# A change to a kernel

A Trainium2 kernel in Tile. Each change is traced through the code before it is run; then its result is given, and at the end why.

## The inputs

From the reference program:

~~~python
D_MODEL = 1024
BATCH = 1
SEQ = 512
DEPTH = 1
PLE_DIM = 256
N_HEADS = 8
HEAD_DIM = 64
N_KV_HEADS = 2
HEADS_PER_GROUP = N_HEADS // N_KV_HEADS
L_CMP = 32
D_STRIDE = 16
CMP_HIDDEN = 256
L_SLC = 64
N_SEL = 16
WINDOW = 512
Q_BLOCK = 128
N_BUCKETS = 32
MAX_EXACT = N_BUCKETS // 2
MAX_DISTANCE = 128
D_CONV = D_MODEL // 2
CONV_WIDTH = 31
D_FF = 2816
FFN_CONV_WIDTH = 3
EPS = 1e-6
NEG = -1e30
FORCE = 1e4
N_CONV_IN = 2 * D_CONV
N_Q = N_HEADS * HEAD_DIM
N_KV = 6 * N_KV_HEADS * HEAD_DIM
N_NSA_GATE = 3 * N_HEADS
N_MERGE = 2 * D_MODEL
N_IN = N_CONV_IN + N_Q + N_KV + N_NSA_GATE + N_MERGE
kernel_name = "hybrid_conformer_nsa_gated_block"
_first_inputs = setup_inputs
_narrow_inputs = setup_inputs
~~~

The reference program's inputs, by name, type and shape:

~~~text
x: float32 [1, 512, 1024]
p: float32 [1, 1, 512, 256]
rel_bias: float32 [32, 8]
norm_mix: float32 [1, 1024]
w_in: float32 [1, 1024, 4376]
conv_dw_w: float32 [1, 31, 512]
conv_dw_b: float32 [1, 512]
conv_ln_g: float32 [1, 512]
conv_ln_b: float32 [1, 512]
w_conv_out: float32 [1, 512, 1024]
cmp_pe_k: float32 [1, 32, 64]
cmp_pe_v: float32 [1, 32, 64]
w_ck1: float32 [1, 2048, 256]
w_ck2: float32 [1, 256, 64]
w_cv1: float32 [1, 2048, 256]
w_cv2: float32 [1, 256, 64]
w_attn_out: float32 [1, 512, 1024]
w_out: float32 [1, 1024, 1024]
norm_ffn: float32 [1, 1024]
w_up: float32 [1, 1024, 5632]
ffn_dw_w: float32 [1, 3, 5632]
ffn_dw_b: float32 [1, 5632]
w_down: float32 [1, 2816, 1024]
norm_ple: float32 [1, 1024]
w_ple_gate: float32 [1, 1024, 1024]
w_ple: float32 [1, 256, 1024]
norm_final: float32 [1024]
~~~

## The kernel

This version passes the check below. Parts that the changes do not touch are left out, as marked.

~~~python
import math
from contextlib import ExitStack
import numpy as np
import concourse.bass as bass
import concourse.tile as tile
from concourse import mybir
from concourse._compat import with_exitstack
F32 = mybir.dt.float32
F32R = mybir.dt.float32r
AF = mybir.ActivationFunctionType
ALU = mybir.AluOpType
AX = mybir.AxisListType
P = 128
S = 512
D = 1024
NT = S // P
KC = D // P
NH = 8
DH = 64
NG = 2
HPG = 4
NCMP = 31
L_CMP = 32
D_CONV = 512
CONV_W = 31
D_FF = 2816
NF = D_FF // P
PLE = 256
EPS = 1e-6
BIG = 1e30
ACT_SCALED = ((2,), (0,), (0, 1), (0, 1, 2))
N_BEFORE = 21
LATE = 2
PARTS = 2
X_AT = 6
CMP_AT = 9
Z_NAMES = "01cv2kKA3BCD"
SCORE_AT = {1: ((0, 1, 2, 3),), 2: ((0, 1), (2, 3)), 3: ((0, 1), (2,), (3,)), 4: ((0, 1), (2,), (3,), ())}
SCALE_AT = {1: ((0, 1, 2, 3),), 2: ((0, 1, 2, 3), ()), 3: ((0, 1), (2, 3), ()), 4: ((0, 2), (1, 3), (), ())}
CAT_WAIT = 1
TAPS_Z = (0.63, 0.63, 0.63, 0.63, 0.63, 0.63, 0.63, 0.63, 0.63, 0.63, 0.63, 0.71, 0.63, 0.63, 0.63, 0.63, 0.72, 0.72, 0.64, 0.7, 0.7, 0.7, 0.7, 0.7)
TAIL = (0, 0.41, 0.03, 0.41, 0.72, 0.86, 0.86, 0.72, 0.34, 0.36, 1.24, 0.86, 1.0, 0.86, 0.86, 0.86, 0.86, 0.86)
FILL = (2.0, 2.08, 2.08, 2.08, 2.08, 1.76, 1.8, 2.08, 1.29, 2.42, 2.42, 2.42, 2.42, 2.05, 2.09, 2.29, 1.86, 2.09)
N_STEPS = (1, 2, 3, 4)
ORDER = [(t, g, b) for t in (3, 2, 1, 0) for g in range(NG) for b in range(2)]
TAPS = (0.53, 0.94, 0.94, 0.94, 0.94, 0.9, 0.9, 0.9, 0.9, 2.1, 1.57, 2.63, 2.1, 0.7, 0.7, 0.7, 0.7, 0.74)
WARM = 3
WJ = 528
VL = 656
C_U = 0
C_Q = 1024
C_KV = 1536
C_NG = 2304
C_MG = 2328
def _t5_bucket(n):
    n = np.maximum(n, 0)
    nf = np.maximum(n, 16).astype(np.float32)
    large = 16 + (np.log(nf / np.float32(16)) / np.float32(math.log(8.0)) * np.float32(16)).astype(np.int32)
    return np.where(n < 16, n, np.minimum(large, 31))
def _constants():
    i = np.arange(VL)
    dist = 511 - i
    neg_onehot = np.zeros((33, VL), np.float32)
    bucket = np.where(dist >= 0, _t5_bucket(dist), 32)
    neg_onehot[bucket, i] = -1.0
    ident = np.eye(P, dtype=np.float32)
    cmask = (np.arange(P)[:, None] >= 16 * np.arange(8)[None, :] + 31).astype(np.float32)
    return neg_onehot, np.ascontiguousarray(np.concatenate([ident, cmask], axis=1))
@with_exitstack
def block_kernel(ctx: ExitStack, tc: tile.TileContext, x, p, rel_bias, norm_mix, w_in, conv_dw_w, conv_dw_b,
# ... lines 71 to 74 left out
    pool = lambda name, bufs, **kw: ctx.enter_context(tc.tile_pool(name=name, bufs=bufs, **kw))
    cst = pool("cst", 1)
    sb = pool("sb", 1)
    psum = pool("psum", 1, space=bass.MemoryType.PSUM)
    dram = pool("dram", 1, space=bass.MemoryType.DRAM)
    PHASE_TAGS = (("A", "B", "VV", "W", "accX", "aT", "oT"),
                  ("x2", "hf", "ppT", "ple", "tt", "second", "gain"))
    phases = [tc.tile_pool(name=name, bufs=1, reuse_waits="tile") for name in ("mixers", "channels")]
    phase = [phases[0].__enter__(), None]
    def next_phase():
        phases[0].__exit__(None, None, None)
        phase[:] = None, ctx.enter_context(phases[1])
    ctx.enter_context(tc.manual_schedule())
    def ps(shape=(P, 512)):
        return psum.tile(list(shape), F32, name="ps", tag="ps", bufs=8)
    def work(name, shape, dtype=F32, tag=None, bufs=1):
        tag = tag or name
        home = next((p_ for p_, tags in zip(phase, PHASE_TAGS) if tag in tags), sb)
        return home.tile(list(shape), dtype, name=name, tag=tag, bufs=bufs)
    def f32(ap):
        return ap.bitcast(F32)
    def hi_of(dst, src, scale=1.0):
        nc.scalar.activation(dst, src, AF.Copy, scale=scale)
    def lo_of(dst, src, hi, engine=nc.vector):
        engine.tensor_tensor(dst, src, f32(hi), op=ALU.subtract)
    def cols(w, k0, nk, c0, n):
        return w[k0 * P:(k0 + nk) * P, c0:c0 + n].rearrange("(k p) n -> p k n", p=P)
    def mm_w(o, hl, j, cs, a_hi, a_lo, start, stop):
        nc.tensor.matmul(o, hl[:, 0, j, cs], a_hi, start=start, stop=False)
        nc.tensor.matmul(o, hl[:, 0, j, cs], a_lo, start=False, stop=False)
        nc.tensor.matmul(o, hl[:, 1, j, cs], a_hi, start=False, stop=stop)
    def mm_block(o, hl, j0, a, start):
        for k in range(4):
            nc.tensor.matmul(o, hl[:, 0, j0 + k, :], a[:, 0, k, :], start=start and k == 0, stop=False, skip_group_check=True)
            nc.tensor.matmul(o, hl[:, 0, j0 + k, :], a[:, 1, k, :], start=False, stop=False, skip_group_check=True)
            nc.tensor.matmul(o, hl[:, 1, j0 + k, :], a[:, 0, k, :], start=False, stop=k == 3, skip_group_check=True)
    def mm_a(o, a_hi, a_lo, w_hi, w_lo, start, stop):
        nc.tensor.matmul(o, a_hi, w_hi, start=start, stop=False)
        nc.tensor.matmul(o, a_hi, w_lo, start=False, stop=False)
        nc.tensor.matmul(o, a_lo, w_hi, start=False, stop=stop)
    pieces = []
    def z_piece(c0):
        pieces.append((("z", c0), [cols(w_in, 0, KC, c0, P)], KC, P, "whl"))
    def cmp_piece(kv, q):
        pieces.append((("cmp", kv, q), [cols((w_ck1, w_cv1)[kv], 4 * q, 4, 0, 256)], 4, 256, None))
    ple = {}
    def rows_pieces(name, w, ks):
        for n in range(2):
            for i in range(0, len(ks), 2):
                nk = len(ks[i:i + 2])
                pieces.append(((name, n, ks[i]), [cols(w, ks[i], nk, 512 * n, 512)], nk, 512, "whl"))
    def ple_piece(n):
        pieces.append((("ple", n), [cols(w_ple, 0, 2, 512 * n, 512)], 2, 512, "whl"))
    def glu_pieces(c):
        return [C_U + D_CONV + c * P, C_U + c * P]
# ... lines 130 to 132 left out
    Z_ORDER = [c0 for name in Z_NAMES for c0 in by_name[name]] + [C_MG + m * P for m in range(16)]
    CMP_AFTER = CMP_AT
# ... lines 135 to 138 left out
    MIX_ORDER = tuple((name, m2) for name in ("co", "ao") for m2 in range(4))
    for name, m2 in MIX_ORDER:
        w = w_conv_out if name == "co" else w_attn_out
        pieces.append(((name, m2), [cols(w, 0, 4, 256 * m2, 256)], 4, 256, "whl"))
    rows_pieces("out", w_out, list(range(KC)))
    def up_raw(f):
        pieces.append((("11raw", f), [cols(w_up, 0, KC, f * P, P)], KC, P, "first"))
        pieces.append((("22raw", f), [cols(w_up, 0, KC, (NF + f) * P, P)], KC, P, "second"))
    def up_sums(*names):
        for name, f in names:
            pieces.append(((name, f), None, 4 if name == "22" else KC, P, "add" if name in ("a", "b") else "sum"))
    FFN_GROUPS = ((0, 7), (7, 14), (14, NF))
    DOWN_IN = {f1 + 1: (f0, f1) for f0, f1 in FFN_GROUPS if f1 < NF}
    up_raw(0)
    up_sums(("a", 0), ("b", 0))
    up_raw(1)
    ple_piece(0)
    up_sums(("11", 0), ("11", 1), ("t12", 0), ("a", 1), ("t12", 1), ("b", 1), ("t34", 0), ("22", 0))
    for f in range(1, NF):
        if f + 1 < NF:
            up_raw(f + 1)
            up_sums(("a", f + 1), ("b", f + 1))
        if f + 2 < NF:
            up_sums(("11", f + 1))
        if f in DOWN_IN:
            f0, f1 = DOWN_IN[f]
            rows_pieces("down%d" % f0, w_down, list(range(f0, f1)))
        up_sums(("t34", f))
        if f + 2 < NF:
            up_sums(("t12", f + 1))
        if f + 2 == NF:
            up_sums(("11", f + 1))
        up_sums(("22", f))
        if f + 2 == NF:
            up_sums(("t12", f + 1))
    rows_pieces("down%d" % FFN_GROUPS[-1][0], w_down, list(range(*FFN_GROUPS[-1])))
    ple_piece(1)
    rows_pieces("gate", w_ple_gate, list(range(KC)))
    CUT = 4
    class Stream:
        limit, parts = CUT, 1
        adds = 2
        dmas = cuts = taken = raws = wholes = seconds = hls = call = 0
        def __init__(self):
            self.raw, self.hl, self.asked, self.stages = {}, {}, {}, []
            self.block, self.sums = {}, {}
        def pump(self, force=False, most=9):
            most += self.cuts
            while self.stages:
                self.work()
            while self.cuts < min(self.dmas, most) and (force or self.asked[self.cuts] < self.call):
                i = self.cuts
                key, _, a, b, tag = pieces[i]
                if tag in ("first", "second"):
                    self.blocks(key[1], self.raw[i], tag)
                elif tag == "add":
                    if self.stages or not self.adds:
                        break
                    self.adds -= 1
                    self.add(*key)
                elif tag == "sum":
                    src, at = self.sums[key]
                    if self.hls >= self.limit or self.call < at:
                        break
                    hl = work("whl", (P, 2, a, b), F32R, tag="whl", bufs=CUT)
                    self.hl[i] = hl
                    self.cut(hl, src, a)
                    self.hls += 1
                    self.seconds -= key[0] == "22"
                    self.raws -= key[0] == "11"
                elif tag is not None:
                    if tag == "whl" and self.hls >= self.limit:
                        break
                    hl = work("whl", (P, 2, a, b), F32R, tag=tag, bufs=CUT if tag == "whl" else 1)
                    self.hl[i] = hl
                    self.cut(hl, self.raw[i], a)
                    self.hls += tag == "whl"
                    self.raws -= key != ("ple", 0)
                self.cuts += 1
            while self.dmas < len(pieces):
                i = self.dmas
                key, srcs, a, b, tag = pieces[i]
                if tag in ("sum", "add"):
                    self.asked[i] = self.call
                    self.dmas += 1
                    continue
                if key == ("ple", 0):
                    ple[0] = work("ple", (P, NT, 512))
                    raw = ple[0][:, 2:4, :]
                else:
                    n, home, most = self.raws, "wraw", 2
                    if tag is None:
                        n, home = self.wholes, "pT"
                    elif tag == "second":
                        n, home = self.seconds, "second"
                        if key[1] > 2:
                            home, most = "pT" if key[1] % 2 else "second", 3
                    if n == most:
                        break
                    raw = work("wraw", (P, a, b), tag=home, bufs=2)
                    self.raws += tag not in (None, "second")
                c = 0
                for src in srcs:
                    n = src.shape[-1]
                    nc.sync.dma_start(raw[:, :, c:c + n], src)
                    c += n
                self.raw[i], self.asked[i] = raw, self.call
                self.seconds += tag == "second"
                self.wholes += tag is None
                self.dmas += 1
            self.call += 1
        def blocks(self, f, raw, tag):
            for name, j in zip(("11", "21") if tag == "first" else ("12", "22"), (0, 4)):
                self.block[name, f] = raw[:, j:j + 4]
            if tag == "first":
                self.sums["11", f] = raw, self.call
            else:
                self.sums["22", f] = raw[:, 4:8], self.call
        def add(self, name, f):
            to = work("tt", (P, KC, P), tag="tt", bufs=3)
            at = lambda name: self.block[name, f]
            sub = lambda to, x_, y_: nc.gpsimd.tensor_tensor(to, x_, y_, op=ALU.subtract)
            if name == "a":
                t1, t2 = to[:, 0:4], to[:, 4:8]
                self.block["t2", f] = t2
                sub(t1, at("12"), at("11"))
                sub(t2, at("22"), t1)
                self.sums["t12", f] = to, self.call + 1
            else:
                sub(to[:, 4:8], at("21"), at("t2"))
                sub(to[:, 0:4], at("22"), at("12"))
                self.sums["t34", f] = to, self.call + 1
        def cut(self, hl, raw, a, engine=nc.vector):
            n = self.parts
            ks = [slice(a * j // n, a * (j + 1) // n) for j in range(n)]
            for j in range(n + 1):
                def stage(j=j):
                    if j < n:
                        hi_of(hl[:, 0, ks[j]], raw[:, ks[j]])
                    if j:
                        lo_of(hl[:, 1, ks[j - 1]], raw[:, ks[j - 1]], hl[:, 0, ks[j - 1]], engine)
                self.stages.append(stage)
            self.work()
        def work(self):
            if self.stages:
                self.stages.pop(0)()
        def take(self, *key):
            while pieces[self.taken][4] in ("first", "second", "add"):
                self.taken += 1
            i = self.taken
            assert pieces[i][0] == key, (pieces[i][0], key)
            if i >= self.cuts - 2:
                while self.stages:
                    self.work()
            self.taken += 1
            for _ in range(9):
                if self.cuts <= i:
                    self.pump(force=True)
                    while self.stages:
                        self.work()
            return self.hl[i] if pieces[i][4] is not None else self.raw[i]
        def done(self):
            self.hls -= 1
        def done_raw(self):
            self.wholes -= 1
    st = Stream()
    x_rows = x.rearrange("(t p) d -> t p d", p=P)
    xt = []
    def load_x(t):
        xt.append(work("xin", (P, D), tag="act", bufs=8))
        nc.sync.dma_start(xt[t], x_rows[t])
    def load_gain(g):
        gb = work("gain", (P, D), tag="gain") if phase[1] else work("gain", (P, D), tag="oT", bufs=2)
        nc.sync.dma_start(gb, bass.AP(tensor=g.tensor, offset=g.offset, ap=[[0, P], [1, D]]))
        return gb[:, 0:512], gb[:, 512:D]
    VNG = ((0, 3), (3, 3), (6, 2))
    vraw = work("vraw", (P, KC, 280), tag="B", bufs=2)
    def load_vng(k0, nk):
        nc.sync.dma_start(vraw[:, k0:k0 + nk, 0:P], cols(w_in, k0, nk, C_KV + 3 * P, P))
        nc.sync.dma_start(vraw[:, k0:k0 + nk, P:280], cols(w_in, k0, nk, C_KV + 5 * P, P + 24))
# ... lines 319 to 321 left out
    ci = cst.tile([P, P + 8], F32, name="ci")
# ... lines 323 to 330 left out
    load_x(3)
    st.pump()
    sg = cst.tile([P, NT, 3 * NH], F32, name="sg")
    mhalf = cst.tile([P, 1], F32, name="mhalf")
    nc.gpsimd.memset(mhalf, -0.5)
    ones = work("ones", (1, P), tag="sc", bufs=2)
    nc.gpsimd.memset(ones, 1.0)
    gain = [ps(), ps()]
    for n in range(2):
# ... lines 340 to 344 left out
    class Norm:
        def __init__(self, row, gain):
            self.row, self.gain = row, gain
            self.ss = work("ss", (P, 3), tag="ss", bufs=8)
        def half(self, n):
            return self.row[:, n * 512:(n + 1) * 512]
        def square_sum(self, i, n):
            junk = work("junk", (P, 512), tag="tmp", bufs=3)
            nc.scalar.activation(junk, self.half(n), AF.Square, scale=D ** -0.5, accum_out=self.ss[:, i:i + 1])
        def first(self):
            self.square_sum(0, 0)
            nc.gpsimd.tensor_scalar(self.ss[:, 1:2], self.ss[:, 0:1], EPS, None, op0=ALU.add)
        def second(self):
            self.square_sum(2, 1)
            self.finish()
        def finish(self):
            ss = self.ss
            self.rs = work("rstd", (P, 1), tag="rstd", bufs=4)
            nc.gpsimd.tensor_tensor(self.rs, ss[:, 2:3], ss[:, 1:2], op=ALU.add)
            nc.gpsimd.tensor_tensor(self.rs, self.rs, mhalf, op=ALU.pow)
        def rows(self, halves=False):
            if halves:
                self.h = [work("hhalf", (P, 512), tag="S", bufs=8) for _ in range(2)]
            else:
                h = work("hrow", (P, 2, 512), tag="pT", bufs=2)
                self.h = [h[:, n] for n in range(2)]
            for n in range(2):
                nc.vector.scalar_tensor_tensor(self.h[n], self.half(n), self.rs, self.gain[n],
                                               op0=ALU.mult, op1=ALU.mult)
        def to_T(self, hT, t):
            for n in range(2):
                pt = ps((P, 4, P))
                for k in range(4):
                    nc.tensor.transpose(pt[:, k, :], self.h[n][:, k * P:(k + 1) * P], ident)
                ks, ts = slice(4 * n, 4 * n + 4), slice(t * P, (t + 1) * P)
                hi_of(hT[:, 0, ks, ts], pt)
                lo_of(hT[:, 1, ks, ts], pt, hT[:, 0, ks, ts])
    def vec_rows(name, parts):
        R = sum(a.shape[0] for a in parts)
# ... lines 384 to 388 left out
        v = cst.tile([P, R], F32, name=name)
        def turn():
            pt = ps((P, P))
            nc.tensor.transpose(pt[:, :R], nat[:R, :], ident[:R, :R])
            nc.vector.tensor_copy(v, pt[:, :R])
# ... lines 394 to 396 left out
    VV = work("VV", (P, NT, 2 * NG, 2, DH), F32R, tag="VV")
    vng_w, vng_o = [], {}
    def vng_cut(i, engine):
        k0, nk = VNG[i]
        hl = work("vhl", (P, 2, nk, 280), F32R, tag="whl", bufs=CUT)
        hi_of(hl[:, 0], vraw[:, k0:k0 + nk])
        engine.tensor_tensor(hl[:, 1], vraw[:, k0:k0 + nk], f32(hl[:, 0]), op=ALU.subtract)
        vng_w.append(hl)
        st.hls += 1
    def vng(t, *parts):
        if t not in vng_o:
            vng_o[t] = ps((P, 280))
        o = vng_o[t]
# ... lines 410 to 416 left out
        if 2 in parts:
# ... lines 418 to 420 left out
            lo_of(VV[:, t, :, 1, :], v, VV[:, t, :, 0, :])
    norms = [Norm(xt[t], gain) for t in range(NT)]
    def norm_in(t):
        norms[t].first()
        norms[t].second()
        norms[t].rows()
    rel = cst.tile([33, NH], F32, name="rel")
    nc.gpsimd.memset(rel[32:33, :], -BIG)
    nc.sync.dma_start(rel[0:32, :], rel_bias)
    oh = work("oh", (33, VL), tag="act", bufs=8)
# ... lines 431 to 434 left out
    n0.first()
    h0 = work("hrow", (P, 2, 512), tag="pT", bufs=2)
    n0.h = [h0[:, n] for n in range(2)]
    nc.vector.tensor_tensor_reduce(n0.h[1], n0.half(1), n0.half(1), 1.0 / D, 0.0, op0=ALU.mult, op1=ALU.add,
# ... lines 439 to 445 left out
    norms[1].first()
    norms[1].second()
    norms[0].to_T(hT, 0)
    norms[1].rows()
    vng_cut(1, nc.vector)
    norms[2].first()
    norms[2].second()
    vng(0, 0)
    norms[1].to_T(hT, 1)
# ... lines 455 to 457 left out
    norms[3].first()
    norms[3].second()
    vng(0, 2)
    norms[2].to_T(hT, 2)
    norms[3].rows()
    vng(1, 0, 1, 2)
    norms[3].to_T(hT, 3)
    st.pump()
    vng(2, 0, 1, 2)
    turn_convw()
    turn_convv()
    vng(3, 0, 1, 2)
    half_gb = cst.tile([P, 8], F32, name="half_gb")
    nc.gpsimd.tensor_scalar(half_gb, convv[:, 4:12], 0.5, None, op0=ALU.mult)
    for _ in VNG:
        st.done()
    st.pump()
    W = work("W", (P, NH, WJ), tag="W")
    vdram = dram.tile([16, NH, VL], F32, name="vdram")
    def bias_table():
        vrow = work("vrow", (NH, VL), tag="act", bufs=8)
        for c0, c1 in ((0, 512), (512, VL)):
            pv = ps()
            nc.tensor.matmul(pv[:NH, :c1 - c0], rel, oh[:, c0:c1], start=True, stop=True)
            nc.scalar.activation(vrow[:, c0:c1], pv[:NH, :c1 - c0], AF.Copy)
        return vrow
    def bias_store(vrow):
        nc.sync.dma_start(vdram.rearrange("c h i -> h c i"), vrow.unsqueeze(1).to_broadcast([NH, 16, VL]))
    def bias_load():
        for a in range(0, P, 16):
            nc.sync.dma_start(W[a:a + 16], bass.AP(tensor=vdram.tensor, offset=vdram.offset + 127 - a,
                                                   ap=[[NH * VL - 1, 16], [VL, NH], [1, WJ]]))
            yield
    def z_chunk(c0, evac):
        st.pump()
        hl = st.take("z", c0)
        o = ps()
        for k in range(KC):
            mm_w(o, hl, k, slice(0, P), hT[:, 0, k, :], hT[:, 1, k, :], k == 0, k == KC - 1)
            if k % 2 == 1:
                st.work()
            yield
        st.done()
        evac(o)
    KQ = work("KQ", (P, 2, 2, NG, S), F32R, tag="B", bufs=2)
    QQ = work("QQ", (P, NH, S), F32R, tag="B", bufs=2)
    def k_evac(b, o):
        halves = (slice(0, DH), slice(DH, P))
        for g in range(NG):
            hi_of(KQ[halves[0], b, 0, g, :], o[halves[g], :])
        for g in range(NG):
            lo_of(KQ[halves[0], b, 1, g, :], o[halves[g], :], KQ[halves[0], b, 0, g, :])
        for part in range(2):
            for g in range(NG):
                hi_of(KQ[halves[1], b, part, g, :], f32(KQ[halves[0], b, part, g, :]))
    def q_evac(c, o):
        halves = (slice(0, DH), slice(DH, P))
        for r in range(2):
            hi_of(QQ[halves[0], 2 * c + r, :], o[halves[r], :], -0.125)
        for r in range(2):
            nc.vector.scalar_tensor_tensor(QQ[halves[1], 2 * c + r, :], o[halves[r], :], -0.125,
                                           f32(QQ[halves[0], 2 * c + r, :]), op0=ALU.mult, op1=ALU.subtract)
    KCt = cst.tile([P, 2, NG, 32], F32R, name="KCt")
    VC = cst.tile([32, NG, 2, DH], F32R, name="VC")
    nc.gpsimd.memset(f32(KCt), 0.0)
    nc.gpsimd.memset(f32(VC), 0.0)
    peT = cst.tile([P, 2, L_CMP], F32, name="peT")
    w2k = cst.tile([P, 2, 2, DH], F32, name="w2k")
    w2v = cst.tile([P, 2, DH], F32, name="w2v")
    def load_pe():
        pe_nat = work("pe_nat", (L_CMP, 2, NG, DH), tag="sc", bufs=2)
        for g in range(NG):
            nc.sync.dma_start(pe_nat[:, 0, g, :], cmp_pe_k)
            nc.sync.dma_start(pe_nat[:, 1, g, :], cmp_pe_v)
        return pe_nat
    def turn_pe(pe_nat):
        pe_ps = ps((P, 2, L_CMP))
        for kv in range(2):
            nc.tensor.transpose(pe_ps[:, kv, :], pe_nat[:, kv].rearrange("l g d -> l (g d)"), ident[:L_CMP, :L_CMP])
        nc.vector.tensor_copy(peT, pe_ps)
    def load_w2():
        for a in range(2):
            nc.sync.dma_start(w2k[:, :, a, :], w_ck2.rearrange("(k p) d -> p k d", p=P))
        nc.sync.dma_start(w2v, w_cv2.rearrange("(k p) d -> p k d", p=P))
    kpe, Xw = {}, {}
    def kpe_evac(kv, o):
        for ab in range(2):
            kp = work("kpe", (P, 512), tag="S", bufs=8)
            pe = peT[:, kv, 16 * ab:16 * ab + 16]
            nc.vector.tensor_tensor(kp.rearrange("p (c l) -> p c l", l=16), o.rearrange("p (c l) -> p c l", l=16),
                                    pe.unsqueeze(1).to_broadcast([P, 32, 16]), op=ALU.add)
            kpe[kv, ab] = kp
    def cmp_x(kv):
        Xw[kv] = []
        for ab in range(2):
            xa = work("X", (P, NG, S), tag="act", bufs=8)
            for g in range(NG):
                for r in range(2):
                    nc.sync.dma_start(xa[r * DH:(r + 1) * DH, g, 0:S - r], kpe[kv, ab][g * DH:(g + 1) * DH, r:S])
            Xw[kv].append(xa)
# ... lines 558 to 572 left out
    def cmp_hidden(kv):
        hid[kv] = work("hid", (P, 2, 2 * NCMP), tag="sc", bufs=2)
        for hf in range(2):
            nc.scalar.activation(hid[kv][:, hf, :], hid_ps[kv][hf].rearrange("p g c -> p (g c)"), AF.Gelu_apprx_tanh)
    def cmp_k():
        o = ps((P, NG, NCMP))
        for hf in range(2):
            nc.tensor.matmul(o.rearrange("p g c -> p (g c)"), w2k[:, hf].rearrange("p a d -> p (a d)"),
                             hid[0][:, hf, :], start=hf == 0, stop=hf == 1)
        hi_of(KCt[:, 0, :, 0:NCMP], o)
        lo_of(KCt[:, 1, :, 0:NCMP], o, KCt[:, 0, :, 0:NCMP])
    def cmp_v():
        o = ps((NCMP, NG, DH))
        for g in range(NG):
            for hf in range(2):
                nc.tensor.matmul(o[:, g, :], hid[1][:, hf, g * NCMP:(g + 1) * NCMP], w2v[:, hf, :],
                                 start=hf == 0, stop=hf == 1)
        hi_of(VC[0:NCMP, :, 0, :], o)
        lo_of(VC[0:NCMP, :, 1, :], o, VC[0:NCMP, :, 0, :])
    s2 = {}
    acc = work("acc", (P, 4, 512), tag="accX")
    chains = []
    def gate_evac(c, o):
        s2[c] = work("s2", (P, 512), tag="tmp", bufs=3)
        nc.scalar.activation(s2[c], o, AF.Sigmoid)
    def conv_evac(c, o):
        while c >= 3 and len(conv_left(c - 3)):
            next(conv_pace.gen)
        a = work("aT", (P, CONV_W - 1 + S), tag="aT", bufs=3)
        nc.gpsimd.memset(a[:, :CONV_W - 1], 0.0)
        nc.vector.tensor_tensor(a[:, CONV_W - 1:], o, s2[c], op=ALU.mult)
        k = CONV_W - 1
        nc.scalar.activation(acc[:, c, :], a[:, k:k + S], AF.Identity, scale=convw[:, 4 * k + c:4 * k + c + 1],
                             bias=convv[:, c:c + 1])
        chains.append([(c, a, k) for k in range(CONV_W - 1)])
# ... lines 608 to 664 left out
    def conv_left(c):
        return [1 for chain in chains for x_ in chain if x_[0] == c]
    mg = {}
    def mg_evac(m, o):
        if m % 2 == 0:
            mg[m // 2] = work("mg", (P, 2, 512), tag="act", bufs=8)
        nc.scalar.activation(mg[m // 2][:, m % 2, :], o, AF.Tanh, scale=0.5)
# ... lines 672 to 674 left out
    def part_hi(pt, n):
        n_pT[0] += 1
        if n_pT[0] % 3 == 0 and LATE == 2:
            a = work("pT", (P, 2, 512), F32R, tag="whl", bufs=CUT)
        else:
            a = work("pT", (P, 2, 512), F32R, tag="pT", bufs=2)
        hi_of(a[:n, 0, :], pt[:n])
        return a, lambda: lo_of(a[:n, 1, :], pt[:n], a[:n, 0, :])
    def pv_mm(po, v, a, n, start, stop):
        nc.tensor.matmul(po, v, a[:n, 0, :], start=start, stop=False)
        nc.tensor.matmul(po, v, a[:n, 1, :], start=False, stop=stop)
# ... lines 686 to 700 left out
    def cmp_probs(t):
        n = 8 * t + 8
        sc = sc_of[t]
        r = work("cr", (P, NH), tag="cr", bufs=2)
        nc.vector.tensor_reduce(r, sc[:, :, :n], axis=AX.X, op=ALU.add)
        nc.vector.reciprocal(r, r)
        nc.vector.tensor_tensor(r, r, sg[:, t, 0:3 * NH:3], op=ALU.mult)
        if t == 0:
            nc.vector.tensor_tensor(sc[:, :, :n], sc[:, :, :n], cmask.unsqueeze(1).to_broadcast([P, NH, n]), op=ALU.mult)
        nc.vector.tensor_tensor(sc[:, :, :n], sc[:, :, :n], r.unsqueeze(2).to_broadcast([P, NH, n]), op=ALU.mult)
    class Unit:
        def __init__(self, t, g, b):
            self.t, self.g, self.b, self.nk = t, g, b, (t + 1) * P
            self.m = work("am", (P, HPG), tag="am", bufs=4)
            self.sum = work("asum", (P, HPG), tag="asum", bufs=4)
            per = min(HPG, 512 // self.nk)
            self.n_s = HPG // per
            self.use_act = s_live[0] + self.n_s > 8
            if self.use_act:
                tiles = [work("S", (P, 2, 512), tag="act", bufs=8) for _ in range((self.n_s + 1) // 2)]
                halves = [x_[:, i, :] for x_ in tiles for i in range(2)]
            else:
                halves = [work("S", (P, 512), tag="S", bufs=8) for _ in range(self.n_s)]
                s_live[0] += self.n_s
            self.S = [halves[j // per][:, (j % per) * self.nk:(j % per + 1) * self.nk] for j in range(HPG)]
# ... lines 726 to 738 left out
        def expo(self, j):
            nc.scalar.activation(self.S[j], self.S[j], AF.Exp, scale=-1.0, bias=self.m[:, j:j + 1],
                                 accum_out=self.sum[:, j:j + 1])
        def ratio(self):
            self.r = work("ar", (P, HPG), tag="ar", bufs=4)
            s0 = self.g * HPG * 3 + 1 + self.b
            nc.vector.reciprocal(self.r, self.sum)
            nc.vector.tensor_tensor(self.r, self.r, sg[:, self.t, s0:s0 + 3 * HPG - 2:3], op=ALU.mult)
        def scale(self, j):
            if j in ACT_SCALED[self.t]:
                nc.scalar.activation(self.S[j], self.S[j], AF.Copy, scale=self.r[:, j:j + 1])
            else:
                nc.vector.tensor_scalar(self.S[j], self.S[j], self.r[:, j:j + 1], None, op0=ALU.mult)
        def turned(self, k):
            pt = ps()
            for j in range(HPG):
                nc.tensor.transpose(pt[:, j * P:(j + 1) * P], self.S[j][:, k * P:(k + 1) * P], ident)
            if k == self.t and not self.use_act:
                s_live[0] -= self.n_s
            return part_hi(pt, P)
        def pv(self, k, a):
            key = self.t, self.g
            first = key not in po_of
            if first:
                po_of[key] = ps()
            pv_mm(po_of[key], VV[:, k, self.b * NG + self.g].rearrange("p a d -> p (a d)"), a, P, first, False)
    s_live = [0]
    def cmp_turned(t, g):
        n = 8 * t + 8
        pt = ps()
        for j in range(HPG):
            nc.tensor.transpose(pt[:n, j * P:(j + 1) * P], sc_of[t][:, g * HPG + j, :n], ident)
        return part_hi(pt, n)
    def cmp_pv(t, g, a):
        n = 8 * t + 8
        pv_mm(po_of[t, g], VC[:n, g].rearrange("p a d -> p (a d)"), a, n, False, True)
    def o_evac(t, g):
        po = po_of[t, g]
        ts = slice(t * P, (t + 1) * P)
        tmp = work("otmp", (DH, 512), tag="tmp", bufs=3)
        nc.scalar.activation(tmp, po[DH:P, :], AF.Copy)
        for r in range(2):
            a = po[0:DH, :].rearrange("p (j q) -> p j q", q=P)[:, r::2, :]
            b_ = tmp.rearrange("p (j q) -> p j q", q=P)[:, r::2, :]
            nc.vector.tensor_tensor(oT[g][r * DH:(r + 1) * DH, :, ts], a, b_, op=ALU.add)
    def attention(order):
        units = [None] * len(order)
        cmp_seen, late = {}, []
        def step(place, fn=None):
            late.append(fn)
            yield place
            if len(late) > LATE:
                f = late.pop(0)
                if f:
                    f()
        def ahead(i):
            if i < len(order):
                units[i] = Unit(*order[i])
                t = order[i][0]
                if t not in cmp_seen:
                    cmp_seen[t] = i
                    cmp_scores(t)
        def close(i):
            if i < len(order):
                units[i].ratio()
                if cmp_seen[order[i][0]] == i:
                    cmp_probs(order[i][0])
# ... lines 806 to 815 left out
        exps = []
        for i, key in enumerate(order):
            t, g, b = key
            u = units[i]
            n = max(t + 1, N_STEPS[t])
# ... lines 821 to 847 left out
                def fn(t=t, g=g, a=a):
                    cmp_pv(t, g, a)
                    o_evac(t, g)
# ... lines 851 to 853 left out
    class Pace:
        def __init__(self, gen, rate):
            self.gen, self.rate, self.credit, self.live = gen, rate, 0.0, True
        def __call__(self, n=1.0):
            self.credit += self.rate * n
            while self.live and self.credit >= 1:
                self.credit -= 1
                try:
                    next(self.gen)
                except StopIteration:
                    self.live = False
        def drain(self):
            while self.live:
                self.credit = 1
                self.rate = 0
                self()
    conv_pace = Pace(conv_steps(), 1.0)
    def run(gen):
        for _ in gen:
            conv_pace()
    def evac_of(c0):
        if c0 < D_CONV:
            return lambda o: conv_evac(c0 // P, o)
        if c0 < C_Q:
            return lambda o: gate_evac((c0 - D_CONV) // P, o)
        if c0 < C_KV:
            return lambda o: q_evac((c0 - C_Q) // P, o)
        if c0 < C_KV + 2 * P:
            return lambda o: kpe_evac((c0 - C_KV) // P, o)
        if c0 < C_NG:
            return lambda o: k_evac((c0 - C_KV - 2 * P) // (2 * P), o)
        return lambda o: mg_evac((c0 - C_MG) // P, o)
    vrow = bias_table()
    st.parts = PARTS
# ... lines 888 to 922 left out
    def part_conv():
        for c in range(4):
            hi_of(cat[:, 0, 0, c, :], acc[:, c, :])
            lo_of(cat[:, 0, 1, c, :], acc[:, c, :], cat[:, 0, 0, c, :])
    def mixer_out(name, kind, m2, done):
        st.pump()
        hl = st.take(name, m2)
        for mm in range(2):
            m = 2 * m2 + mm
            o = ps()
            for k in range(4):
# ... lines 934 to 939 left out
    def conv_done_(m, o):
        g_ = mg[m // 2][:, m % 2, :]
        nc.vector.scalar_tensor_tensor(g_, g_, 1.0, o, op0=ALU.add, op1=ALU.mult)
    def fill_steps():
        nonlocal cat
        for c0 in Z_ORDER[N_BEFORE:]:
            yield from z_chunk(c0, evac_of(c0))
        conv_pace.drain()
        tail_pace.drain()
        cat = work("cat", (P, 2, 2, 4, S), F32R, tag="A")
        part_conv()
        for _ in range(CAT_WAIT):
            yield
        for m2 in range(4):
            yield from mixer_out("co", 0, m2, conv_done_)
    fill = Pace(fill_steps(), 1.0)
    for g in range(NG):
# ... lines 957 to 959 left out
    st.limit = CUT - 1 if LATE == 2 else CUT
# ... lines 961 to 968 left out
    st.limit, st.parts = CUT, 1
# ... lines 970 to 974 left out
    def attn_done(m, o):
        ysum[m] = work("t1", (P, 512), tag="S", bufs=8)
        nc.vector.scalar_tensor_tensor(ysum[m], mg[4 + m // 2][:, m % 2, :], 1.0, o, op0=ALU.add, op1=ALU.mult)
        nc.vector.tensor_tensor(ysum[m], ysum[m], mg[m // 2][:, m % 2, :], op=ALU.add)
    prows = []
    def load_p(tt):
        pr = work("prow", (P, 2, PLE), tag="tmp", bufs=3)
        nc.sync.dma_start(pr, p[2 * tt * P:2 * (tt + 1) * P, :].rearrange("(t p) e -> p t e", p=P))
        prows.append(pr)
    def p_parts(t):
        pt = ps((P, 2, P))
        for k in range(2):
            nc.tensor.transpose(pt[:, k, :], prows[t // 2][:, t % 2, k * P:(k + 1) * P], ident)
        ts = slice(t * P, (t + 1) * P)
        hi_of(ppT[:, 0, :, ts], pt)
        lo_of(ppT[:, 1, :, ts], pt, ppT[:, 0, :, ts])
    load_p(0)
    load_p(1)
    yT = {}
    for m2 in range(4):
        for _ in mixer_out("ao", 1, m2, attn_done):
            pass
        for m in (2 * m2, 2 * m2 + 1):
            yT[m] = work("y", (P, 2, 512), F32R, tag="act", bufs=8)
            hi_of(yT[m][:, 0], ysum[m], 0.5)
            nc.vector.scalar_tensor_tensor(yT[m][:, 1], ysum[m], 0.5, f32(yT[m][:, 0]), op0=ALU.mult, op1=ALU.subtract)
    next_phase()
    x2 = work("x2", (P, NT, D))
    ppT = work("ppT", (P, 2, 2, S), F32R)
    def rows_product(name, ks, a_of, done, late=None, filler=None, between=None, last=None, banks=None, order=range(NT),
                     cut_on=False):
        for n in range(2):
            o = [banks(n, t) if banks else ps() for t in range(NT)]
            def part(t, kk, hl):
                for j, k in enumerate(kk):
                    a_hi, a_lo = a_of(k, t)
                    mm_a(o[t], a_hi, a_lo, hl[:, 0, j, :], hl[:, 1, j, :], k == ks[0], k == ks[-1])
            hls = []
            for i in range(0, len(ks), 2):
                kk = ks[i:i + 2]
                st.pump()
                hl = st.take(name, n, ks[i])
                hls.append((kk, hl))
                if n == 0 or late is None:
                    for t in range(NT):
                        part(t, kk, hl)
                        if late is None and kk[-1] == ks[-1]:
                            done(t, n, o[t])
                        st.work()
                    st.done()
            if late is None:
                continue
            if n == 0:
                if name != "gate" and not cut_on:
                    st.pump()
                for t in range(NT):
                    done(t, n, o[t])
                    if name != "gate" and not cut_on and t == 1:
                        st.work()
                continue
            if between:
                between()
            before = None
            for t in order:
                if t == NT - 1 and last:
                    last(hls, o[t])
                    break
                for i, (kk, hl) in enumerate(hls):
                    part(t, kk, hl)
                    st.work()
                    if t == NT - 1:
                        st.done()
                        if i < 2:
                            st.pump()
                    if cut_on and before is not None:
                        late(before, i)
                done(t, n, o[t])
                if cut_on:
                    st.pump()
                elif before is not None:
                    late(before)
                before = t
            if filler:
                filler()
            if not last and not cut_on:
                late(NT - 1)
    def ple_half(n):
        hl = st.take("ple", n)
        if n:
            ple[n] = work("ple", (P, NT, 512), tag="hf", bufs=7)
        for t in range(NT):
            ts = slice(t * P, (t + 1) * P)
            o = ps()
            for k in range(2):
                mm_a(o, ppT[:, 0, k, ts], ppT[:, 1, k, ts], hl[:, 0, k, :], hl[:, 1, k, :], k == 0, k == 1)
            nc.scalar.activation(ple[n][:, t, :], o, AF.Copy, scale=0.5)
        st.done()
    def residual(t, n, o, gain):
        xs = x2[:, t, n * 512:(n + 1) * 512]
        nc.vector.tensor_tensor(xs, o, xs, op=ALU.add)
        if gain is None:
            return
        if n == 0:
            norms[t] = Norm(x2[:, t, :], gain)
            norms[t].first()
        else:
            norms[t].second()
            if gain is not gain_f:
                norms[t].rows()
    hf, hsum = {}, {}
    EVERY = ("s1", "s2", "s3", "s4", "a22")
    def row_sums(t):
        if t < 2:
            return
        a11, a12, a21, a22 = *norms[t - 2].h, *norms[t].h
        s12, s34 = [work("hsum", (P, 2, 512), tag="pT", bufs=2) for _ in range(2)]
        s1, s2, s3, s4 = s12[:, 0], s12[:, 1], s34[:, 0], s34[:, 1]
        hsum[t] = s1, s2, s3, s4
        nc.vector.tensor_tensor(s1, a21, a22, op=ALU.add)
        nc.vector.tensor_tensor(s2, s1, a11, op=ALU.subtract)
        nc.gpsimd.tensor_tensor(s3, a11, a21, op=ALU.subtract)
        nc.gpsimd.tensor_tensor(s4, a12, s2, op=ALU.subtract)
    def turn_halves(t, names):
        src_of = dict(zip(EVERY, (*hsum[t], norms[t].h[1]))) if t >= 2 else \
            dict(zip(("a11", "a12"), norms[t].h))
        for name in names if t >= 2 else ("a11", "a12"):
            src = src_of[name]
            if name not in hf:
                hf[name] = work("hf", (P, 2, 4, 256), F32R, tag="hf", bufs=7)
            pt = ps((P, 4, P))
            for k in range(4):
                nc.tensor.transpose(pt[:, k, :], src[:, k * P:(k + 1) * P], ident)
            ts = slice(t % 2 * P, t % 2 * P + P)
            hi_of(hf[name][:, 0, :, ts], pt)
            lo_of(hf[name][:, 1, :, ts], pt, hf[name][:, 0, :, ts])
    def fw(k, c):
        return ffnw[k // 2][:, (k % 2) * 44 + c:(k % 2) * 44 + c + 1]
    gates, values = [ps(), ps()], [ps(), ps()]
    LO, HI = slice(0, 256), slice(256, 512)
    act, first = {}, {}
    class Pair:
        def __init__(self, f):
            self.f, self.gate, self.value = f, gates[f % 2], values[f % 2]
            self.b1 = self.t12 = None
        def m1(self):
            self.first = ps()
            self.b1 = self.b1 or st.take("11", self.f)
            mm_block(self.first[:, LO], self.b1, 0, hf["a11"], True)
        def seed_value(self):
            nc.scalar.activation(self.value[:, HI], self.first[:, LO], AF.Copy)
        def seed_gate(self):
            nc.scalar.activation(self.gate[:, LO], self.first[:, LO], AF.Copy)
        def take_t12(self):
            if self.t12 is None:
                self.t12 = st.take("t12", self.f)
                return lambda: None
            return st.done
        def m5(self):
            used = self.take_t12()
            o = ps()
            mm_block(o[:, LO], self.t12, 0, hf["s1"], True)
            used()
            self.m5_ = work("m5", (P, 256), tag="sc", bufs=2)
            nc.scalar.activation(self.m5_, o[:, LO], AF.Copy)
        def m6(self):
            used = self.take_t12()
            mm_block(self.value[:, HI], self.t12, 4, hf["s2"], False)
            used()
            nc.scalar.activation(self.value[:, LO], self.value[:, HI], AF.Copy)
        def m2(self):
            mm_block(self.gate[:, LO], self.b1, 4, hf["a12"], False)
            st.done()
        def m7(self):
            self.t34 = st.take("t34", self.f)
            mm_block(self.value[:, HI], self.t34, 0, hf["s3"], False)
            nc.scalar.activation(self.gate[:, HI], self.value[:, HI], AF.Copy)
        def m3(self):
            b22 = st.take("22", self.f)
            mm_block(self.value[:, LO], b22, 0, hf["s4"], False)
            st.done()
        def m4(self):
            mm_block(self.gate[:, HI], self.t34, 4, hf["a22"], False)
            st.done()
        def taps(self, u, o, c):
            for k in (1, 0):
                d = 2 - k
                nc.vector.scalar_tensor_tensor(u[:, d:], o[:, :S - d], fw(k, c), u[:, d:], op0=ALU.mult, op1=ALU.add)
        def after(self):
# ... lines 1163 to 1179 left out
            yield
            o = uv if f + 1 in DOWN_IN or f >= NF - 2 else ps()
            nc.vector.tensor_tensor(o, self.gate, uv, op=ALU.mult)
            a = act[f] = work("a", (P, 2, 512), F32R, tag="act", bufs=8)
            hi_of(a[:, 0], o)
            yield
            lo_of(a[:, 1], o, a[:, 0])
    gain_f = load_gain(norm_ffn)
    for t in range(NT):
        p_parts(t)
    for t in range(NT):
        nc.sync.dma_start(x2[:, t, :], x_rows[t])
    pairs = {}
    def ready(t):
        norms[t].rows(halves=True)
        row_sums(t)
    def out_done(t, n, o):
        residual(t, n, o, gain_f)
        if n and t != 3:
            ready(t)
    TURNS = {(0, 2): (0, ()), (2, 3): (2, ("s1", "s2")), (1, 2): (1, ()), (1, 3): (2, ("s3", "s4", "a22"))}
    def out_late(t, i):
        if (t, i) in TURNS:
            turn_halves(*TURNS[t, i])
    def before_last():
        ready(3)
        st.adds = len(pieces)
        st.pump(most=1)
        ple_half(0)
        st.work()
        pairs[0] = Pair(0)
        pairs[0].m1()
        st.work()
        turn_halves(3, ("s1",))
        pairs[0].seed_value()
        pairs[0].seed_gate()
        pairs[1] = Pair(1)
        pairs[1].m1()
        turn_halves(3, ("s2",))
        pairs[1].seed_value()
        pairs[1].seed_gate()
    rows_product("out", list(range(KC)),
                 lambda k, t: (yT[k][:, 0, t * P:(t + 1) * P], yT[k][:, 1, t * P:(t + 1) * P]),
                 out_done, out_late, before_last,
                 banks=lambda n, t: (gates + values)[t] if n else ps(), order=(0, 2, 1, 3), cut_on=True)
    tails = []
    def step():
        for tail in list(tails):
            if next(tail, tails) is tails:
                tails.remove(tail)
    def slot(product, then=None, cut=True):
        product()
        if then:
            then()
        st.work()
        if cut:
            st.pump()
        step()
    def down(f0, f1, gain, *late, **kw):
        rows_product("down%d" % f0, list(range(f0, f1)),
                     lambda k, t: (act[k][:, 0, t * P:(t + 1) * P], act[k][:, 1, t * P:(t + 1) * P]),
                     lambda t, n, o: residual(t, n, o, gain), *late, **kw)
    def drain():
        while tails:
            step()
    for f in range(NF):
        this, coming = pairs[f], pairs.get(f + 1)
        if f == 0:
            slot(this.m5)
            turn_halves(3, ("s3",))
            slot(coming.m2)
            slot(this.m6)
            turn_halves(3, ("s4",))
            slot(coming.m5)
            turn_halves(3, ("a22",))
            slot(this.m7)
            slot(this.m2)
        else:
            cut = f not in DOWN_IN
            slot(this.m6, cut=cut)
            if f > 1:
                slot(this.m2, cut=cut and f + 1 < NF)
            else:
                step()
            if f + 1 < NF:
                coming = pairs[f + 1] = Pair(f + 1)
            if f in DOWN_IN:
                coming.b1 = st.take("11", f + 1)
                step()
                step()
                st.pump(most=1)
                step()
                st.work()
                drain()
                down(*DOWN_IN[f], None)
            if f + 2 < NF:
                slot(coming.m1)
            else:
                step()
            slot(this.m7)
            slot(coming.m5 if f + 2 < NF else coming.m1 if f + 1 < NF else this.m5)
        tails.append(this.after())
        slot(this.m3, coming.seed_value if 0 < f < NF - 1 else None)
        slot(this.m4, coming.seed_gate if 0 < f < NF - 1 else None)
    drain()
    gain_p = load_gain(norm_ple)
    hpT = [work("hpT", (P, 2, KC, P), F32R, tag="hf", bufs=7) for t in range(NT)]
    down(*FFN_GROUPS[-1], gain_p, lambda t: norms[t].to_T(hpT[t], 0), lambda: ple_half(1))
    gain_o = load_gain(norm_final)
    out_rows = out.rearrange("(t p) d -> t p d", p=P)
    sig = {}
    def gate(t, c0, c1, o):
        s_ = work("pg", (P, 512), tag="S", bufs=8)[:, :c1 - c0]
        nc.scalar.activation(s_, o, AF.Tanh, scale=0.5)
        nc.vector.scalar_tensor_tensor(s_, s_, 1.0, ple[c0 // 512][:, t, c0 % 512:c0 % 512 + c1 - c0], op0=ALU.add, op1=ALU.mult)
        nc.vector.tensor_tensor(x2[:, t, c0:c1], x2[:, t, c0:c1], s_, op=ALU.add)
    def gate_done(t, n, o):
        gate(t, n * 512, n * 512 + 512, o)
        if n == 0:
            norms[t] = Norm(x2[:, t, :], gain_o)
        else:
            norms[t].square_sum(2, 1)
            finish(t)
    def finish(t):
        norms[t].finish()
        nc.vector.tensor_tensor(x2[:, t, 512:], x2[:, t, 512:], gain_o[1], op=ALU.mult)
        nc.scalar.activation(x2[:, t, 0:512], x2[:, t, 0:512], AF.Copy, scale=norms[t].rs)
        nc.vector.tensor_scalar(x2[:, t, 512:], x2[:, t, 512:], norms[t].rs, None, op0=ALU.mult)
        nc.sync.dma_start(out_rows[t, :, 512:], x2[:, t, 512:])
        nc.sync.dma_start(out_rows[t, :, 0:512], x2[:, t, 0:512])
    def gate_last(hls, o):
        t = NT - 1
        ss = norms[t].ss
        for h in range(2):
# ... lines 1314 to 1320 left out
        for h in range(2):
# ... lines 1322 to 1324 left out
            if h == 0:
                nc.gpsimd.tensor_tensor(ss[:, 1:2], ss[:, 1:2], ss[:, 0:1], op=ALU.add)
        finish(t)
    def gate_first():
        for t in range(NT):
            norms[t].first()
            nc.vector.tensor_tensor(x2[:, t, 0:512], x2[:, t, 0:512], gain_o[0], op=ALU.mult)
# ... lines 1332 to 1334 left out
_INS = ["x", "p", "rel_bias", "norm_mix", "w_in", "conv_dw_w", "conv_dw_b", "conv_ln_g", "conv_ln_b", "w_conv_out",
        "cmp_pe_k", "cmp_pe_v", "w_ck1", "w_ck2", "w_cv1", "w_cv2", "w_attn_out", "w_out", "norm_ffn", "w_up",
        "ffn_dw_w", "ffn_dw_b", "w_down", "norm_ple", "w_ple_gate", "w_ple", "norm_final"]
_LAYERED = set(_INS) - {"x", "p", "rel_bias", "norm_final"}
def kernel(**inputs):
# ... lines 1340 to 1343 left out
    for name in _INS:
        a = np.asarray(inputs[name])
        if name in _LAYERED or name == "x":
            a = a[0]
        elif name == "p":
# ... lines 1349 to 1351 left out
    for name, a in arrays.items():
        args[name[3:]] = nc.dram_tensor(name, a.shape, mybir.dt.from_np(a.dtype), kind="ExternalInput").ap()
    args["out"] = nc.dram_tensor("out_0", (S, D), F32, kind="ExternalOutput").ap()
# ... lines 1355 to 1359 left out
~~~

## The check

Each version is built for the chip and then run in the instruction-level simulator with its race detector on. The run must end, and the outputs must be finite and agree with the reference within bounds. A version can fail by a data race, a semaphore race, a deadlock, NaN or inf, wrong values, a read of memory that it has not written, or a refusal by the build. The simulator fills memory that was never written with NaN and refuses most reads of bytes that still belong to an earlier tile. Tile gives a tile its slot at its first write; tiles of one tag take their slots in the order in which the code first writes them, while other ready work may be reordered; a deadlock over slots is found when the kernel is built.

## Change 1, to the kernel above

~~~diff
--- before.py
+++ after.py
@@ -153,7 +153,7 @@
     up_sums(("a", 0), ("b", 0))
     up_raw(1)
     ple_piece(0)
-    up_sums(("11", 0), ("11", 1), ("t12", 0), ("a", 1), ("t12", 1), ("b", 1), ("t34", 0), ("22", 0))
+    up_sums(("11", 0), ("a", 1), ("11", 1), ("t12", 0), ("t34", 0), ("b", 1), ("t12", 1), ("22", 0))
     for f in range(1, NF):
         if f + 1 < NF:
             up_raw(f + 1)
@@ -177,11 +177,12 @@
     CUT = 4
     class Stream:
         limit, parts = CUT, 1
-        adds = 2
+        adds = 1
         dmas = cuts = taken = raws = wholes = seconds = hls = call = 0
         def __init__(self):
             self.raw, self.hl, self.asked, self.stages = {}, {}, {}, []
             self.block, self.sums = {}, {}
+            self.last, self.mark = None, work("mark", (P, 1))
         def pump(self, force=False, most=9):
             most += self.cuts
             while self.stages:
@@ -203,6 +204,8 @@
                     hl = work("whl", (P, 2, a, b), F32R, tag="whl", bufs=CUT)
                     self.hl[i] = hl
                     self.cut(hl, src, a)
+                    if key[0] == "22" and key[1] > 0 or key == ("11", 0):
+                        self.last = f32(hl[:, 1, a - 1, P - 1:])
                     self.hls += 1
                     self.seconds -= key[0] == "22"
                     self.raws -= key[0] == "11"
@@ -231,8 +234,8 @@
                         n, home = self.wholes, "pT"
                     elif tag == "second":
                         n, home = self.seconds, "second"
-                        if key[1] > 2:
-                            home, most = "pT" if key[1] % 2 else "second", 3
+                        if key[1] > 1:
+                            home, most = "second" if key[1] % 2 else "pT", 3
                     if n == most:
                         break
                     raw = work("wraw", (P, a, b), tag=home, bufs=2)
@@ -260,6 +263,9 @@
             sub = lambda to, x_, y_: nc.gpsimd.tensor_tensor(to, x_, y_, op=ALU.subtract)
             if name == "a":
                 t1, t2 = to[:, 0:4], to[:, 4:8]
+                if self.last is not None:
+                    nc.gpsimd.tensor_copy(self.mark, self.last)
+                    self.last = None
                 self.block["t2", f] = t2
                 sub(t1, at("12"), at("11"))
                 sub(t2, at("22"), t1)
@@ -1050,7 +1056,7 @@
                         late(before, i)
                 done(t, n, o[t])
                 if cut_on:
-                    st.pump()
+                    st.pump(most=1 if t == NT - 1 else 9)
                 elif before is not None:
                     late(before)
                 before = t
@@ -1091,8 +1097,9 @@
         s1, s2, s3, s4 = s12[:, 0], s12[:, 1], s34[:, 0], s34[:, 1]
         hsum[t] = s1, s2, s3, s4
         nc.vector.tensor_tensor(s1, a21, a22, op=ALU.add)
+        st.work()
         nc.vector.tensor_tensor(s2, s1, a11, op=ALU.subtract)
-        nc.gpsimd.tensor_tensor(s3, a11, a21, op=ALU.subtract)
+        nc.vector.tensor_tensor(s3, a11, a21, op=ALU.subtract)
         nc.gpsimd.tensor_tensor(s4, a12, s2, op=ALU.subtract)
     def turn_halves(t, names):
         src_of = dict(zip(EVERY, (*hsum[t], norms[t].h[1]))) if t >= 2 else \
@@ -1197,19 +1204,20 @@
         residual(t, n, o, gain_f)
         if n and t != 3:
             ready(t)
-    TURNS = {(0, 2): (0, ()), (2, 3): (2, ("s1", "s2")), (1, 2): (1, ()), (1, 3): (2, ("s3", "s4", "a22"))}
+        if n and t == 0:
+            st.adds = 2
+    TURNS = {(0, 2): (0, ()), (2, 3): (2, ("s1", "s2")), (1, 2): (2, ("s3", "s4", "a22")), (1, 3): (1, ())}
     def out_late(t, i):
         if (t, i) in TURNS:
             turn_halves(*TURNS[t, i])
+        if t == 1 and i in (1, 3):
+            st.pump(most=1)
     def before_last():
         ready(3)
         st.adds = len(pieces)
-        st.pump(most=1)
         ple_half(0)
-        st.work()
         pairs[0] = Pair(0)
         pairs[0].m1()
-        st.work()
         turn_halves(3, ("s1",))
         pairs[0].seed_value()
         pairs[0].seed_gate()
@@ -1218,6 +1226,7 @@
         turn_halves(3, ("s2",))
         pairs[1].seed_value()
         pairs[1].seed_gate()
+        st.pump(most=1)
     rows_product("out", list(range(KC)),
                  lambda k, t: (yT[k][:, 0, t * P:(t + 1) * P], yT[k][:, 1, t * P:(t + 1) * P]),
                  out_done, out_late, before_last,
@@ -1250,10 +1259,10 @@
             slot(coming.m2)
             slot(this.m6)
             turn_halves(3, ("s4",))
+            slot(this.m2)
+            slot(this.m7)
+            turn_halves(3, ("a22",))
             slot(coming.m5)
-            turn_halves(3, ("a22",))
-            slot(this.m7)
-            slot(this.m2)
         else:
             cut = f not in DOWN_IN
             slot(this.m6, cut=cut)
~~~

### Trace

1. The diff, hunk by hunk.
 - `up_sums`: reorders the sums of blocks 0 and 1 (tags `whl`, `tt`).
 - `adds` 2→1; new `self.last` and tile `mark` (P,1) in `sb`.
 - After a "sum" cut, `self.last` names a column of the new `whl` tile.
 - `22raw` homes: from f=2, even f goes to `pT`, odd f to `second`, with limit 3. Before, this began at f=3 with the parity reversed.
 - `add("a")`: a GpSimd copy of `last` into `mark`.
 - `rows_product`: the pump after the last row cuts at most 1.
 - `row_sums`: a `st.work()`; `s3` moves to Vector.
 - `out_done`: `st.adds = 2` after row 0. `TURNS` is swapped; `out_late` gains two pumps.
 - `before_last`: loses a pump and two `work` calls, and gains a pump at the end.
 - f=0 slots: reordered m2, m7, a22, coming.m5.

2. Does the piece order still match the takes? Without raw and add pieces the list runs ple 0, 11(0), 11(1), t12(0), t34(0), t12(1), 22(0). The takes are `ple_half(0)`, `pairs[0].m1`, `pairs[1].m1`, then `this.m5` (t12 0), `this.m7` (t34 0), `coming.m5` (t12 1) and `m3` (22 0). `coming.m2` and `this.m2` use `b1` and take nothing. The `assert pieces[i][0] == key` holds.

3. Tag `tt`, 3 slots: a(0), b(0), a(1), then b(1). b(1) needs a(0)'s slot, whose last reader is the cut of t12(0); that piece precedes b(1). a(2) needs b(0)'s slot, read last by t34(0), also earlier. No cycle.

4. Is the `mark` copy legal, and does it read written bytes? `hl[:, 1, a - 1, P - 1:]` is [P,1] in SBUF, viewed as F32, and GpSimd reads SBUF. `cut` emits only the hi stage at once, so the lo column is still pending when `last` is set. The add branch has `if self.stages or not self.adds: break`, so the lo write is emitted before the copy. From 22(f), f>0, to a(f+2), and from 11(0) to a(1), no `whl` piece intervenes, so the slot has not passed to a newer tile. Inside `__init__`, `work` is the enclosing function, not the method. This is sound.

5. `s3` on Vector reads two SBUF tiles, both at partition 0, and writes SBUF; legal. `a11` and `a21` come from `rows(halves=True)`, and `ready` calls `row_sums` only after that.

6. Now the new `22raw` home. Index the pieces from "out": O0..O7 = 0..7, 11raw0 = 8, 22raw0 = 9, a0 = 10, b0 = 11, 11raw1 = 12, 22raw1 = 13, ple0 = 14, 11(0) = 15, a1 = 16, 11(1) = 17, t12(0) = 18, t34(0) = 19, b1 = 20, t12(1) = 21, 22(0) = 22, 11raw2 = 23, 22raw2 = 24. Part of `mixer_out` is left out, so the exact lead on entry is not visible. The n=1 pumps bring the state to the following whatever that lead is.

7. In the n=1 half, the four `out` pieces O4..O7 hold all four `whl` slots (`hls` = 4) until row 3. With O7 cut, `raws` counts 11raw0 and 11raw1 = 2, and `seconds` counts 22raw0 and 22raw1 = 2. ple0 has no limit check, and sums and adds only advance `dmas`, so `dmas` stops at 23 on `n == most` (raws 2). a0 spends the single add; b0 waits until row 0's `done` sets `adds = 2`, then runs.

8. Order is (0,2,1,3). Row 2's `done` calls `ready(2)`, and `row_sums(2)` writes two `pT` tiles, s12(2) and s34(2). These fill both slots (`bufs=2`).

9. Row 3:
 - i=0: `st.done()` gives hls 3; the pump cuts ple0, hls 4. `raws` is unchanged, since `key != ("ple", 0)` is false.
 - i=1: done, hls 3; the pump cuts 11(0), and `raws` drops to 1. The same pump's DMA loop issues 11raw2 into `wraw`, then reaches 22raw2.

10. For 22raw2, `key[1] > 1` is now true with f=2, so home is "pT" and most is 3; n is 2, so there is no break. `raw = work(..., tag="pT", bufs=2)` and its DMA are emitted here. Before the change f=2 kept home "second" with most 2, and n == 2 broke the loop until 22(0) was cut. That held it back beyond all the `hsum` tiles.

11. Could 11(0) be cut only after `before_last`? If the i=1 pump missed it, `out_late(1, 1)`, `out_late(1, 3)` and the pump after `done(3)` remain, with `hls` falling by two more. It sits before a1, so the add budget (a0, b0) does not block it. `before_last` is the `filler`, called after the row loop. So 22raw2 precedes `ready(3)` in code.

12. `ready(3)` then runs `row_sums(3)`, which needs two more `pT` tiles. First-write order within the tag is s12(2), s34(2), raw22(2), s12(3), s34(3). s12(2) and s34(2) are freed by `turn_halves(2, ...)`, emitted at (2,3) and (1,2). Their two slots go to raw22(2) and s12(3).

13. s34(3) now needs one of those two.
 - s12(3) is freed only after its readers, among them `nc.gpsimd.tensor_tensor(s4, a12, s2, ...)`. s4 is the second half of s34(3), so that instruction itself needs the slot: a closed cycle.
 - raw22(2) is freed after a2 and b2 on GpSimd, which come after s4 in code, and after the cut of 22(2). Its lo write is on Vector, after the `s3` subtraction that makes the first write to s34(3). The blocked `s3` holds everything written behind it on Vector. The kernel is under `manual_schedule`, which fixes that order.
 Neither slot can ever come free: the wait is circular.

14. Does the tag-order rule let s34(3) overtake raw22(2)? Tiles of one tag are first written in code order, so it does not. Sizes do not help either: the raw tile (P, 8, 128) and the `hsum` tile (P, 2, 512) are both 4 KiB, one slot each.

15. Remaining places. In steady state, live seconds f, f+1, f+2 split over `second` and `pT` with at most two each, so the new parity fits there. The swapped `TURNS` draw on `hf` with 7 names for 7 buffers. The f=0 slot reorder leaves `seed_gate` before m7 and moves m2 before it; m7 overwrites only the gate's HI half.

16. Forecast: the one fault found is certain on every schedule. 22raw(2) enters `pT` between the `hsum` tiles of rows 2 and 3, and s34(3) waits for a slot that only s4, which itself writes s34(3), or work behind s3 and s4 can release. The build should find this slot deadlock.

Verdict before the run: it deadlocks (chance of passing: 4 in 100).

### Result

The version deadlocked.

~~~text
DeadlockException: Deadlock detected!
Tile wraw_3749 (needed by I-3750, InstDMACopy from kernel.py::246) is waiting for a slot of tag 'wraw' (without tag= or offset=, a tile's tag is its name) of pool 'sb' (bufs=2); all of that tag's slots are held by wraw_3518, wraw_3688.
Tile hsum_3765 (needed by I-3769, InstTensorTensor from kernel.py::1102) is waiting for a slot of tag 'pT' of pool 'sb' (bufs=2); all of that tag's slots are held by hsum_3764, wraw_3690.
If the tiles on a line above must be live at the same time, raise bufs= for their tag or give some of them another tag.
  line 1364, in kernel: with tile.TileContext(nc) as tc:
~~~

## Trying a fix

Steps 9 to 13 found it: `wraw_3690` is 22raw2 and `hsum_3764` is s12(3), the two holders of `pT`; I-3769 needs `hsum_3765`, s34(3). `wraw_3749`, 11raw3, waits behind 11raw1, whose reader b1 is stalled. 22raw2 must take its slot after row 3's sums.

~~~diff
--- before.py
+++ after.py
@@ -179,4 +179,5 @@
         limit, parts = CUT, 1
         adds = 1
+        hold = True
         dmas = cuts = taken = raws = wholes = seconds = hls = call = 0
         def __init__(self):
@@ -236,4 +237,6 @@
                         n, home = self.seconds, "second"
                         if key[1] > 1:
+                            if self.hold:
+                                break
                             home, most = "second" if key[1] % 2 else "pT", 3
                     if n == most:
@@ -1215,4 +1218,5 @@
     def before_last():
         ready(3)
+        st.hold = False
         st.adds = len(pieces)
         ple_half(0)
~~~

The first writes in `pT` become s12(2), s34(2), s12(3), s34(3), raw22(2). The last waits only for row 3's s1 and s2, turned before the closing pump of `before_last` issues it. Pieces through 22(0) are already asked for, and 11raw3 waits for b1, which needs neither new load. The remaining risks are a later order fault that the build had not reached, the space for `mark`, and left-out lines. Chance of passing: 86 in 100.

The patched version passed the check.

The pass confirms that 22raw2 taking its "pT" slot after row 3's sums removes the deadlock, and that `mark` fits; the patched version was not run on a chip. The patch cures the fault for the check. It gives up the load of 22raw2 during row 3 and `ready(3)`, and keeps the new homes and every other hunk. That `wraw_3749` is 11raw3 and 11raw1 holds its slot is read from the order of the pieces; the message prints only tile numbers.

## Why change 1 failed

The deciding rule is the stated one: tiles of one tag are first written in the order in which the code writes them. An early load therefore keeps its place in front of row 3's sums, although its own readers come later.

In the passing kernel, `key[1] > 2` left f=2 on "second" with limit 2. Its load waited until 22(0) was cut, long after both sums of row 3 were written.

On a chip. The build stops while the instructions are being ordered, so no program exists and nothing reaches a chip.

The trace in hindsight. Steps 10 to 13 decided it and hold. The trace did not foresee the message's first line: after 11(1) is cut, 11raw3 is asked for too and waits on "wraw". That line fits 11(1) being cut before `ready(3)`, which also supports step 7's count of adds. Step 6 could not see the left-out part of `mixer_out` and held that the lead on entry does not matter; the message agrees with the state it gave. The other checks, such as the `mark` copy and the new f=0 slots, are borne out only as far as the patched version, which keeps those lines, passed in the simulator.

To carry over. When a prefetch buffer is moved to a tag that other tiles share, list that tag's first writes in code order. When a prefetch is first written before tiles that must be live together and its own readers come after them, check that the tag has slots for all of them at once.
